# A ninth expert-weight buffer made from the modulation rows, with the router tables, the up-bias staging and the down-weight layout rearranged around it

A Trainium2 kernel in raw Bass, reviewed for correctness before it was run.

## The reference

~~~python
import jax, jax.numpy as jnp
from jax import lax
import numpy as np
D_MODEL = 1024
BATCH = 1
SEQ = 256
DEPTH = 1
GRID_W = 64
CTX_LEN = 256
N_MIXERS = 2
N_HEADS = 16
HEAD_DIM = D_MODEL // N_HEADS
NA_MAX_ROWS = 8
NA_COLS = 16
POOL_SIZES = (2, 4, 8, 16)
N_POOL_GROUPS = len(POOL_SIZES)
POOL_GROUP_DIM = D_MODEL // N_POOL_GROUPS
N_EXPERTS = 32
TOP_K = 4
D_EXPERT = D_MODEL
SWIGLU_LIMIT = 7.0
SWIGLU_ALPHA = 1.702
RMS_EPS = 1e-6
N_ATTN_LAYERS = (DEPTH + N_MIXERS - 1) // N_MIXERS
N_POOL_LAYERS = DEPTH // N_MIXERS
kernel_name = 'hybrid_natten_pool_moe_dit'
def rms_norm(x, g):
    xf = x.astype(jnp.float32)
    y = xf * lax.rsqrt(jnp.mean(xf * xf, axis=-1, keepdims=True) + RMS_EPS)
    return (y * g.astype(jnp.float32)).astype(x.dtype)
def adaln(cond, w, b):
    mod = jax.nn.silu(cond) @ w + b
    return jnp.split(mod, 6, axis=-1)
def modulate(x, g, shift, scale):
    return rms_norm(x, g) * (1 + scale) + shift
def neighbourhood_attention(q, k, v, k_ctx, v_ctx, rpb):
    B, L, H, Dh = q.shape
    rows = L // GRID_W
    kh = min(NA_MAX_ROWS, rows)
    kw = NA_COLS
    q = q * (Dh ** -0.5)
    qg = q.reshape(B, rows, GRID_W, H, Dh).transpose(1, 0, 2, 3, 4)
    kg = k.reshape(B, rows, GRID_W, H, Dh)
    vg = v.reshape(B, rows, GRID_W, H, Dh)
    r_idx = jnp.arange(rows)
    row_start = jnp.clip(r_idx - kh // 2, 0, rows - kh)
    c_idx = jnp.arange(GRID_W)
    col_start = jnp.clip(c_idx - kw // 2, 0, GRID_W - kw)
    col_win = col_start[:, None] + jnp.arange(kw)[None, :]
    dc = col_win - c_idx[:, None] + (NA_COLS - 1)
    def row_block(args):
        q_r, r, r0 = args
        k_blk = lax.dynamic_slice_in_dim(kg, r0, kh, axis=1)
        v_blk = lax.dynamic_slice_in_dim(vg, r0, kh, axis=1)
        k_win = k_blk[:, :, col_win]
        v_win = v_blk[:, :, col_win]
        dr = r0 + jnp.arange(kh) - r + (NA_MAX_ROWS - 1)
        bias = rpb[:, dr[:, None, None], dc[None, :, :]]
        s_loc = jnp.einsum('bchd,bicjhd->bhcij', q_r, k_win, preferred_element_type=jnp.float32)
        s_loc = s_loc + bias.transpose(0, 2, 1, 3)[None].astype(jnp.float32)
        s_loc = s_loc.reshape(B, H, GRID_W, kh * kw)
        s_ctx = jnp.einsum('bchd,bnhd->bhcn', q_r, k_ctx, preferred_element_type=jnp.float32)
        p = jax.nn.softmax(jnp.concatenate([s_loc, s_ctx], axis=-1), axis=-1).astype(v.dtype)
        p_loc = p[..., :kh * kw].reshape(B, H, GRID_W, kh, kw)
        p_ctx = p[..., kh * kw:]
        return (jnp.einsum('bhcij,bicjhd->bchd', p_loc, v_win)
                + jnp.einsum('bhcn,bnhd->bchd', p_ctx, v_ctx))
    o = lax.map(row_block, (qg, r_idx, row_start))
    return o.transpose(1, 0, 2, 3, 4).reshape(B, L, H * Dh)
def context_attention(q, k, v):
    B, C, H, Dh = q.shape
    s = jnp.einsum('bqhd,bkhd->bhqk', q * (Dh ** -0.5), k, preferred_element_type=jnp.float32)
    p = jax.nn.softmax(s, axis=-1).astype(v.dtype)
    return jnp.einsum('bhqk,bkhd->bqhd', p, v).reshape(B, C, H * Dh)
def multiscale_pool(h, w, b, scale):
    B, L, D = h.shape
    hf = h.astype(jnp.float32)
    csum = jnp.concatenate([jnp.zeros((B, 1, D), jnp.float32), jnp.cumsum(hf, axis=1)], axis=1)
    t = jnp.arange(L)
    diffs = []
    for g, size in enumerate(POOL_SIZES):
        sl = slice(g * POOL_GROUP_DIM, (g + 1) * POOL_GROUP_DIM)
        lo = jnp.clip(t - size // 2, 0, L)
        hi = jnp.clip(t - size // 2 + size, 0, L)
        cnt = (hi - lo).astype(jnp.float32)[None, :, None]
        mean = (csum[:, hi, sl] - csum[:, lo, sl]) / cnt
        diffs.append(mean - hf[:, :, sl])
    diff = jnp.stack(diffs, axis=2).astype(h.dtype)
    y = jnp.einsum('blgc,gcd->blgd', diff, w) + b
    return y.reshape(B, L, D) * scale
def moe(x, w_router, b_router, w_up, b_up, w_down, b_down):
    B, L, D = x.shape
    xt = x.reshape(B * L, D)
    logits = (xt @ w_router + b_router).astype(jnp.float32)
    top_v, top_i = lax.top_k(logits, TOP_K)
    top_w = jax.nn.softmax(top_v, axis=-1)
    gates = jnp.sum(jax.nn.one_hot(top_i, N_EXPERTS, dtype=jnp.float32) * top_w[..., None], axis=1)
    out = jnp.zeros((B * L, D), jnp.float32)
    for e in range(N_EXPERTS):
        hid = xt @ w_up[e] + b_up[e]
        x_glu = jnp.minimum(hid[:, :D_EXPERT], SWIGLU_LIMIT)
        x_lin = jnp.clip(hid[:, D_EXPERT:], -SWIGLU_LIMIT, SWIGLU_LIMIT)
        act = x_glu * jax.nn.sigmoid(SWIGLU_ALPHA * x_glu) * (x_lin + 1)
        y = act @ w_down[e] + b_down[e]
        out = out + gates[:, e:e + 1] * y.astype(jnp.float32)
    return out.astype(x.dtype).reshape(B, L, D)
def setup_inputs(seed: int = 0) -> dict:
    key = jax.random.key(seed)
    ks = jax.random.split(key, 20)
    f32 = jnp.float32
    D = D_MODEL
    nrm = lambda k, shape, s: jax.random.normal(k, shape, f32) * s
    return {
        'x': nrm(ks[0], (BATCH, SEQ, D), 1.0),
        'c': nrm(ks[1], (BATCH, D), 1.0),
        'ctx': nrm(ks[2], (BATCH, CTX_LEN, D), 1.0),
        'c_ctx': nrm(ks[3], (D,), 1.0),
        'ada_w': nrm(ks[4], (DEPTH, D, 6 * D), 0.5 * D ** -0.5),
        'ada_b': nrm(ks[5], (DEPTH, 6 * D), 0.02),
        'norm_g': 1.0 + nrm(ks[6], (DEPTH, 4, D), 0.05),
        'na_w_qkv': nrm(ks[7], (N_ATTN_LAYERS, D, 3 * D), D ** -0.5),
        'na_w_o': nrm(ks[8], (N_ATTN_LAYERS, D, D), D ** -0.5),
        'na_rpb': nrm(ks[9], (N_ATTN_LAYERS, N_HEADS, 2 * NA_MAX_ROWS - 1, 2 * NA_COLS - 1), 0.1),
        'pool_w': nrm(ks[10], (N_POOL_LAYERS, N_POOL_GROUPS, POOL_GROUP_DIM, POOL_GROUP_DIM), POOL_GROUP_DIM ** -0.5),
        'pool_b': nrm(ks[11], (N_POOL_LAYERS, N_POOL_GROUPS, POOL_GROUP_DIM), 0.02),
        'pool_scale': 1.0 + nrm(ks[12], (N_POOL_LAYERS, D), 0.1),
        'moe_w_router': nrm(ks[13], (DEPTH, D, N_EXPERTS), D ** -0.5),
        'moe_b_router': nrm(ks[14], (DEPTH, N_EXPERTS), 0.01),
        'moe_w_up': nrm(ks[15], (DEPTH, N_EXPERTS, D, 2 * D_EXPERT), D ** -0.5),
        'moe_b_up': nrm(ks[16], (DEPTH, N_EXPERTS, 2 * D_EXPERT), 0.02),
        'moe_w_down': nrm(ks[17], (DEPTH, N_EXPERTS, D_EXPERT, D), D_EXPERT ** -0.5),
        'moe_b_down': nrm(ks[18], (DEPTH, N_EXPERTS, D), 0.02),
    }
def reference(x, c, ctx, c_ctx, ada_w, ada_b, norm_g, na_w_qkv, na_w_o, na_rpb, pool_w, pool_b, pool_scale,
              moe_w_router, moe_b_router, moe_w_up, moe_b_up, moe_w_down, moe_b_down):
    B, L, D = x.shape
    C = ctx.shape[1]
    h_ctx = ctx
    for i in range(DEPTH):
        mixer = i % N_MIXERS
        ctx_needed = any(j % N_MIXERS == 0 for j in range(i + 1, DEPTH))
        sh1, sc1, g1, sh2, sc2, g2 = [m[:, None, :] for m in adaln(c, ada_w[i], ada_b[i])]
        if mixer == 0 or ctx_needed:
            csh1, csc1, cg1, csh2, csc2, cg2 = adaln(c_ctx, ada_w[i], ada_b[i])
            hc = modulate(h_ctx, norm_g[i, 0], csh1, csc1)
        hx = modulate(x, norm_g[i, 0], sh1, sc1)
        if mixer == 0:
            a = i // N_MIXERS
            qkv_x = (hx @ na_w_qkv[a]).reshape(B, L, 3, N_HEADS, HEAD_DIM)
            qkv_c = (hc @ na_w_qkv[a]).reshape(B, C, 3, N_HEADS, HEAD_DIM)
            q, k, v = qkv_x[:, :, 0], qkv_x[:, :, 1], qkv_x[:, :, 2]
            qc, kc, vc = qkv_c[:, :, 0], qkv_c[:, :, 1], qkv_c[:, :, 2]
            mx = neighbourhood_attention(q, k, v, kc, vc, na_rpb[a]) @ na_w_o[a]
            if ctx_needed:
                mc = context_attention(qc, kc, vc) @ na_w_o[a]
        else:
            p = i // N_MIXERS
            mx = multiscale_pool(hx, pool_w[p], pool_b[p], pool_scale[p])
            if ctx_needed:
                mc = multiscale_pool(hc, pool_w[p], pool_b[p], pool_scale[p])
        x = x + g1 * rms_norm(mx, norm_g[i, 1])
        hx2 = modulate(x, norm_g[i, 2], sh2, sc2)
        if ctx_needed:
            h_ctx = h_ctx + cg1 * rms_norm(mc, norm_g[i, 1])
            hc2 = modulate(h_ctx, norm_g[i, 2], csh2, csc2)
            f_all = moe(jnp.concatenate([hx2, hc2], axis=1), moe_w_router[i], moe_b_router[i],
                        moe_w_up[i], moe_b_up[i], moe_w_down[i], moe_b_down[i])
            fx, fc = f_all[:, :L], f_all[:, L:]
            h_ctx = h_ctx + cg2 * rms_norm(fc, norm_g[i, 3])
        else:
            fx = moe(hx2, moe_w_router[i], moe_b_router[i], moe_w_up[i], moe_b_up[i],
                     moe_w_down[i], moe_b_down[i])
        x = x + g2 * rms_norm(fx, norm_g[i, 3])
    return x
_drawn_inputs = setup_inputs
def setup_inputs(seed=0):
    import zlib
    import numpy as np
    out = dict(_drawn_inputs(seed))
    spreads = {}
    factors = {'na_rpb': 4.332, 'moe_b_up': 8.0, 'moe_b_down': 8.0, 'moe_b_router': 2.778}
    for name, (base, spread) in spreads.items():
        noise = np.random.default_rng([zlib.crc32(name.encode()), seed]).standard_normal(out[name].shape)
        drawn = base * np.exp(spread * noise) if base else spread * noise
        out[name] = __import__('jax').numpy.asarray(drawn.astype(out[name].dtype))
    for name, factor in factors.items():
        out[name] = (out[name] * factor).astype(out[name].dtype)
    return out
~~~

## The kernel before

This version passed the check below.

Parts that the change does not touch are left out, as marked.

~~~python
from contextlib import ExitStack
import concourse.bass as bass
import numpy as np
from concourse import mybir
from concourse.alu_op_type import AluOpType as ALU
F32 = mybir.dt.float32
F32R = mybir.dt.float32r
BF16 = mybir.dt.bfloat16
I32 = mybir.dt.int32
ACT = mybir.ActivationFunctionType
AX = mybir.AxisListType
P = 128
D = 1024
TOK = 256
CTX = 256
KC = D // P
HEADS, HD = 16, 64
GRID_W, ROWS, WIN = 64, 4, 16
RPB_ROWS, RPB_COLS = 15, 31
E, TOPK = 32, 4
SLOTS = 64
TWICE = (6, 14, 22)
HALVES = (2, 4, 9, 11, 17, 19, 26, 28)
HALF_SLOTS = SLOTS // 2
SMALL_SHARE = TOK * TOPK * len(HALVES) // (E - 2)
MAX_EXTRA = SMALL_SHARE // (HALF_SLOTS + 1) + (TOK * TOPK - SMALL_SHARE) // (SLOTS + 1) + 1
SECOND = E - 1
FIXED_PLACES = E - 1
PLACE_OF = [p for p in range(FIXED_PLACES) for _ in range(2 if p in TWICE else 1)] + [FIXED_PLACES]
FIXED = len(PLACE_OF) - 1
NCOL = FIXED + 1 + MAX_EXTRA + 1
EPS = 1e-6
NEG = -1.0e30
NOT_A_LOGIT = -3.0e38
LIMIT, ALPHA = 7.0, 1.702
HALF = 512
RING = 12
ADA0, QK, VV, ADA1, ADA2, WO, EXP = 0, 8, 16, 20, 28, 36, 40
PER, UPS = 6, 4
BUFS = 8
BIAS_SLOTS, BIAS_ROWS = 10, 6
def build(nc, x, c, ctx_in, c_ctx, ada_w, ada_b, norm_g, w_qkv, w_o, rpb, w_router, b_router,
          w_up, b_up, w_down, b_down, out):
    with ExitStack() as st:
        def sb(name, shape, dt=F32):
            return st.enter_context(nc.sbuf_tensor(name, shape, dt))
        def also(name, shape):
            with nc.sbuf_tensor(name, shape, F32R) as tensor:
                return tensor
        def sem(name):
            return st.enter_context(nc.semaphore(name))
        pair = [st.enter_context(nc.psum_tensor(f"pair{i}", [P, 2, HALF], F32)) for i in range(4)]
# ... lines 53 to 80 left out
        aT = v_mem[:, 2560:3072].rearrange("p (j s) -> p j s", j=4)
        y_high, y_low = v_round[:, 3072:3584], hT_low_mem[:, 512:1024]
        combT = v_round[:, 3584:3840].rearrange("p (t s) -> p t s", t=2)
        comb_gates = v_mem[:, 3840:4096]
        wr2 = v_mem[:, 3072:3328].rearrange("p (k e) -> p k e", k=KC)
        wr_shift = v_mem[:, 3328:3584].rearrange("p (k e) -> p k e", k=KC)
        part_logit = v_mem[:, 3584:3840].rearrange("p (t s) -> p t s", t=2)
        logit0, wr_sum, ident4 = v_mem[:, 3872:3904], v_mem[:, 3904:3936], v_mem[:, 3968:4000]
        scale2_col, shift2_col = v_mem[:, 3936:3944], v_mem[:, 3944:3952]
        tmp = v_mem[:, 0:2048].rearrange("p (t d) -> p t d", t=2)
        junk = v_mem[:, 2048:3072]
        mod_high, mod = [], []
        for i in range(4):
            mod_high.append(also(f"mod_high{i}", [P, D]))
            mod.append(sb(f"mod{i}", [P, D]))
        gate1, shift2, scale2, gate2 = mod
        h_high = [m[:, :].rearrange("p (k t) -> p k t", k=2) for m in mod_high]
        probs_mem = mod[2], mod[3]
        probs = [m[:, 512 * i:512 * i + 512] for m in probs_mem for i in range(2)]
        gain_high = also("gain_high", [P, D])
        gain = sb("gain", [P, D])
        adab = sb("adab", [P, 3, HALF])
        pT_high = also("pT_high", [P, 1024])
        pT_mem = sb("pT_mem", [P, 1024])
        probsT = hT_mem[:, 2048:4096].rearrange("p (u k t) -> p u k t", u=4, k=4)
        wtmp = pT_mem[:, 0:2 * GRID_W].rearrange("p (i c) -> p i c", i=2)
        grow = pT_mem[0:2 * KC, 640:768]
        crow, csig = pT_mem[0:2 * KC, 768:896], pT_mem[0:2 * KC, 896:1024]
        small = pT_mem[:, 0:12 * E].rearrange("p (i e) -> p i e", e=E)
        pick = pT_mem[:, 384:512].rearrange("p (t s) -> p t s", t=2)
        gT = pT_mem[0:E, 768:768 + TOK]
        comb = pT_mem[:, 512:768].rearrange("p (t a s) -> p t a s", t=2, a=2)
        w_high = [pT_high[:, :], gain_high[:, :]]
        ident = sb("ident", [P, P])
        ones = sb("ones", [P, P])
        before = sb("before", [P, P])
        sel = sb("sel", [P, 2, P])
        pmod = sb("pmod", [P, 1])
        slot_no = sb("slot_no", [P, 2, SLOTS])
        qcol = sb("qcol", [P, 1])
        wmask = sb("wmask", [P, GRID_W])
        neghalf = sb("neghalf", [P, 1])
        condT = sb("condT", [P, KC, 32])
        gcol = sb("gcol", [P, 2 * KC])
        ada_rows = sb("ada_rows", [2 * KC, P])
        scol, hcol = sb("scol", [P, 4, 2, 2]), sb("hcol", [P, 4, 2, 2])
        ssq = sb("ssq", [P, 4])
        ssq2 = sb("ssq2", [P, 2, 2])
        ssq3 = sb("ssq3", [P, 2])
        ssq4 = sb("ssq4", [P, 2])
        ms = sb("ms", [P, 8, 2])
        rstd = sb("rstd", [P, 8, 2])
        nmax = sb("nmax", [P, 2, 2])
        psum_p = sb("psum_p", [P, 2, 2])
        rinv = sb("rinv", [P, 2, 2])
        wr = sb("wr", [P, KC, E])
        br = sb("br", [P, E])
        bup = q_mem[0:E, :]
        xe = hT_mem[:, 0:HALF]
        bup_parts = adab[:, 0:2, :].rearrange("p g n -> p (g n)").bitcast(BF16)[0:3 * E, :]
        bup_part = hT_mem[0:E, 2048:3072].bitcast(BF16)
        bdown = extra[0:E, 2048:3072]
        rank_e, gate_e2 = small[:, 6:8, :], small[:, 4:6, :]
        rT, count, first = mod[1][0:E, 0:TOK], mod[1][0:E, 259:260], mod[1][0:E, 260:261]
        classes = mod[1][0:E, 264:266]
        heavy, small_one, my_turn, twice, over, done = (mod[1][0:E, a:a + 1] for a in range(264, 270))
        middle_turn, heavy_lead, chosen_turn, upto, left, small_lead, at_half = (mod[1][0:E, a:a + 1] for a in range(272, 279))
        more = mod[1][0:E, 280:283]
        owner_fixed, owner_over, base_over, base_fixed = (mod[1][0:E, a:a + NCOL] for a in (704, 768, 832, 896))
        owner, base, place, inside = (mod[1][0:E, a:a + NCOL] for a in (320, 384, 448, 512))
        owner3 = mod[1][0:3 * E, 576:576 + NCOL]
        bsel = mod[1][0:3 * E, 640:640 + SLOTS // 2].bitcast(BF16)
        gate_slot = sb("gate_slot", [P, 1])
        zeros = sb("zeros", [1, P + HALF], BF16)
        rank_col = sb("rank_col", [P, 2, NCOL])
        gate_col = sb("gate_col", [P, 2, NCOL])
        block_no = sb("block_no", [E, NCOL])
        whose_i = sb("whose_i", [1, NCOL], I32)
        total_i = sb("total_i", [1, 1], I32)
        turn = sb("turn", [E, NCOL])
        turn_rank = sb("turn_rank", [E, NCOL])
        middle, last_one, number = sb("middle", [E, 1]), sb("last_one", [E, 1]), sb("number", [E, 1])
        slot_in = [sem(f"slot_in{i}") for i in range(RING)]
        expert_in = [sem(f"expert_in{j}") for j in range(PER)]
# ... lines 165 to 209 left out
        def chunk_here(eng, n):
            eng.wait_ge(slot_in[n % RING], 16 * (n // RING + 1))
        def expert_chunk_here(eng, p, j):
            eng.wait_ge(expert_in[j], p * 16 + 16)
        def slot_of(n):
            return (n + 8) % RING
        def tiles(b):
            rows = HALF_SLOTS if isinstance(b, int) and b < FIXED and PLACE_OF[b] in HALVES else SLOTS
            return P // rows, rows, D * rows // P
        def expert_chunk(p, j):
            i = (PER * p + j) % BUFS
            if i == 0:
                return kT_mem[:, :]
            if i == 1:
                return tokens[:, :, :].rearrange("p a d -> p (a d)")
            return ring[:, 2 * i - 4:2 * i - 2, :].rearrange("p s n -> p (s n)")
        def proj_here(eng, i):
            if i % 8 == 7:
                eng.wait_ge(split_used, i + 1)
            else:
                eng.wait_ge(proj_done, i + 1 - i // 8)
        def step_columns(s):
            what, k = s // KC, s % KC
            if what < 2:
                return slot_of(QK + k), slice(D * what, D * what + D)
            return slot_of(VV + k // 2), slice(D * (k % 2), D * (k % 2) + D)
        def token_rows(src):
            return src[0].rearrange("(t p) d -> p t d", p=P)
        def by_row(t):
# ... lines 239 to 245 left out
        def load_bias(eng, h):
            s = h % BIAS_SLOTS
            for half in range(2):
                first = (h * RPB_ROWS + 5 - half) * RPB_COLS + 15 - (GRID_W - 1)
                src = bass.AP(rpb.tensor, first, [[1, GRID_W], [RPB_COLS, BIAS_ROWS], [1, GRID_W]])
                dst = bias[64 * half:64 * half + 64, s, :]
                eng.dma_start(dst.rearrange("p (i c) -> p i c", i=BIAS_ROWS), src).then_inc(in_bias[s], 16)
        def number_of_blocks(eng):
            eng.wait_ge(tables_ready, 1)
            return eng.value_load(total_i[0:1, 0:1], min_val=FIXED + 1, max_val=FIXED + 1 + MAX_EXTRA)
        LAST_BANKS = ((6, 7), (0, 1))
        TR_BANK = [2 + i % 6 for i in range(8)]
        BC1 = [(0, 0), (0, 1), (0, 2), (0, 3)]
        DUOS = HEADS
        MASK_AT = [5 + i for i in range(HEADS - BIAS_SLOTS)]
        BC_AT = [1, 3, 5, 7]
# ... lines 262 to 264 left out
        def _(sp):
# ... lines 266 to 281 left out
            def load(n):
                if n >= RING:
                    sp.wait_ge(ring_free, n - RING + 1)
                src = source(n)
                dst = wchunk(n)
                if len(src.shape) == 3:
                    dst = dst.rearrange("p (k n) -> p k n", k=2)
                sp.dma_start(dst, src).then_inc(slot_in[n % RING], 16)
            sp.dma_start(tokens[:, 0:2, :], token_rows(x)).then_inc(in_x, 16)
            for n in range(4):
                load(n)
            sp.dma_start(tokens[:, 2:4, :], token_rows(ctx_in)).then_inc(in_ctx, 16)
            for n in range(4, ADA1):
                load(n)
            sp.wait_ge(tr_done, 8)
            for h in range(BIAS_SLOTS):
                load_bias(sp, h)
            for n in range(ADA1, WO):
                load(n)
            for h in range(BIAS_SLOTS, HEADS):
                sp.wait_ge(bias_used, 2 * ((h - BIAS_SLOTS) // 2 + 1))
                load_bias(sp, h)
            for n in range(WO, EXP):
                load(n)
            up_2k = w_up[0].rearrange("e (j p k) n -> e j p (k n)", p=P, k=2)
            down_4k = w_down[0].rearrange("e (j u p k) n -> e j p u (k n)", u=2, p=P, k=2)
            def load_chunk(e, j, p):
                dst = expert_chunk(p, j)
                if j < UPS:
                    src = up_2k[bass.ds(e, 1), j].rearrange("a p n -> (a p) n")
                else:
                    src = down_4k[bass.ds(e, 1), j - UPS].rearrange("a p u n -> (a p) u n")
                    dst = dst.rearrange("p (u n) -> p u n", u=2)
                sp.dma_start(dst, src).then_inc(expert_in[j], 16)
            def load_expert(e, p, chunks=range(PER)):
                for j in chunks:
                    sp.wait_ge(ring_free, EXP + PER * p + j - BUFS + 1)
                    sp.wait_ge(expert_in[j], 16 * p)
                    load_chunk(e, j, p)
            for j in range(2, PER):
                sp.wait_ge(ring_free, ADA2 + 2 * (j - 2) + 2)
                load_chunk(0, j, 0)
            sp.wait_ge(s_done, DUOS)
            load_chunk(0, 0, 0)
            sp.wait_ge(bias_used, DUOS)
            load_chunk(0, 1, 0)
            for j in range(2):
                sp.wait_ge(ring_free, WO + 2 * j + 2)
                sp.wait_ge(expert_in[j], 16)
                load_chunk(SECOND, j, 1)
            load_expert(SECOND, 1, range(2, PER))
            sp.wait_ge(tables_ready, 1)
            for p in range(2, FIXED_PLACES):
                b = PLACE_OF.index(p)
                load_expert(sp.value_load(whose_i[0:1, b:b + 1], min_val=0, max_val=E - 1), p)
            last_block = number_of_blocks(sp)
            with sp.Fori(FIXED, last_block) as b:
                e = sp.value_load(whose_i[0:1, bass.ds(b, 1)], min_val=0, max_val=E - 1)
                for j in range(PER):
                    sp.wait_ge(ring_free, b * PER + (EXP + PER * (FIXED_PLACES - FIXED - 1) + j + 1))
                    load_chunk(e, j, FIXED_PLACES)
            for t in range(2):
                for i in range(2):
                    h = slice(HALF * i, HALF * i + HALF)
                    sp.wait_ge(fin_ready, 2 * t + (i + 1))
                    sp.dma_start(out[0][P * t:P * t + P, h], tmp[:, t, h]).then_inc(out_done, 16)
            sp.wait_ge(out_done, 64)
        @block.gpsimd
        def _(pool):
            g = nc.gpsimd
            n = 0
            g.memset(ones[:, :], 1.0).then_inc(pool_step, 1)
            g.memset(ident[:, :], 0.0).then_inc(pool_step, 1)
            g.memset(zeros[:, :], 0.0)
            g.memset(neghalf[:, :], -0.5).then_inc(consts, 1)
            g.iota(slot_no[:, :, :], [[0, 2], [1, SLOTS]], base=1, channel_multiplier=0,
                   allow_small_or_imprecise_dtypes=True).then_inc(consts, 1)
            pool.wait_ge(pool_step, 2)
            for j in range(4):
                pool.wait_ge(consts, 2 + j)
                g.iota(pmod[32 * j:32 * j + 32, :], [[0, 1]], base=0, channel_multiplier=1,
                       allow_small_or_imprecise_dtypes=True).then_inc(consts, 1)
            pool.wait_ge(consts, 6)
            g.iota(block_no[:, :], [[1, NCOL]], base=0, channel_multiplier=0,
                   allow_small_or_imprecise_dtypes=True).then_inc(consts, 1)
            pool.wait_ge(consts, 7)
            g.affine_select(out=ident[:, :], in_=ident[:, :], compare_op=ALU.not_equal, fill=1.0, base=0,
                            pattern=[[-1, P]], channel_multiplier=1).then_inc(consts, 1)
            g.affine_select(out=before[:, :], in_=ones[:, :], compare_op=ALU.is_gt, fill=0.0, base=0,
                            pattern=[[1, P]], channel_multiplier=-1).then_inc(consts, 1)
            def powers(k, cols):
                pool.wait_ge(ms_ready, k + 1)
                g.tensor_tensor(rstd[:, k, 0:cols], ms[:, k, 0:cols], neghalf[:, 0:1].to_broadcast([P, cols]),
                                ALU.pow).then_inc(rstd_ready, 1)
            powers(0, 2)
            powers(1, 2)
            pool.dma_start(wr[:, :, :], w_router[0].rearrange("(k p) e -> p k e", p=P)).then_inc(in_router, 16)
            pool.dma_start(br[:, :], b_router[0:1, :].to_broadcast([P, E])).then_inc(in_router, 16)
            pool.wait_ge(consts, 9)
            pool.wait_ge(rstd_ready, 2)
            for j in range(2):
                pool.wait_ge(pool_step, 2 + j)
                g.iota(qcol[64 * j:64 * j + 64, :], [[0, 1]], base=GRID_W - 1, channel_multiplier=-1,
                       allow_small_or_imprecise_dtypes=True).then_inc(pool_step, 1)
            pool.wait_ge(pool_step, 4)
            g.iota(wmask[:, :], [[1, GRID_W]], base=0, channel_multiplier=0,
                   allow_small_or_imprecise_dtypes=True).then_inc(pool_step, 1)
            pool.wait_ge(pool_step, 5)
            g.tensor_scalar(qcol[:, :], qcol[:, :], -float(WIN // 2), 0.0, ALU.add, ALU.max).then_inc(pool_step, 1)
            pool.wait_ge(pool_step, 6)
            g.tensor_scalar(qcol[:, :], qcol[:, :], float(GRID_W - WIN), 0.0, ALU.min, ALU.add).then_inc(pool_step, 1)
            pool.wait_ge(pool_step, 7)
            g.tensor_scalar(wmask[:, :], wmask[:, :], qcol[:, 0:1], None, ALU.subtract).then_inc(pool_step, 1)
            pool.wait_ge(pool_step, 8)
            g.tensor_scalar(wtmp[:, 0, :], wmask[:, :], 0.0, NEG, ALU.is_lt, ALU.mult).then_inc(pool_step, 1)
            g.tensor_scalar(wtmp[:, 1, :], wmask[:, :], float(WIN - 1), NEG, ALU.is_gt, ALU.mult).then_inc(pool_step, 1)
            pool.wait_ge(pool_step, 10)
            g.tensor_tensor(wmask[:, :], wtmp[:, 0, :], wtmp[:, 1, :], ALU.add).then_inc(pool_step, 1)
            pool.wait_ge(pool_step, 11)
            for j in range(4):
                pool.wait_ge(ctx_high, j + 1)
                g.tensor_tensor(hT_low[:, 2 * j:2 * j + 2, TOK:2 * TOK], hT[:, 2 * j:2 * j + 2, TOK:2 * TOK],
                                h_high[j][:, :, TOK:2 * TOK], ALU.subtract).then_inc(ctx_split, 1)
            def gain_row(i):
                if i == 1:
                    pool.wait_ge(split_used, 24)
                else:
                    pool.wait_ge(bc_dve, 2 * i - 2)
                pool.dma_start(gain[:, :], norm_g[0][i:i + 1, :].to_broadcast([P, D])).then_inc(in_gain, 16)
            def mask_bias(h):
                s = h % BIAS_SLOTS
                pool.wait_ge(in_bias[s], 32 * (h // BIAS_SLOTS + 1))
                rows8 = bias[:, s, :].rearrange("p (i c) -> p i c", c=GRID_W)
                g.tensor_tensor(rows8, rows8, wmask[:, :].unsqueeze(1).to_broadcast([P, BIAS_ROWS, GRID_W]),
                                ALU.add).then_inc(bias_ready, 1)
            for h in range(BIAS_SLOTS):
                mask_bias(h)
            gain_row(1)
            for m in range(DUOS):
                pool.wait_ge(sum_inv, m + 1)
                for j in range(2):
                    pr = probs[2 * (m % 2) + j]
# ... lines 424 to 434 left out
        def _(sc):
            s = nc.scalar
            sc.dma_start(crow[0:KC, :], c.rearrange("a (k p) -> (a k) p", p=P)).then_inc(in_c, 16)
            sc.dma_start(crow[KC:2 * KC, :], c_ctx.rearrange("(k p) -> k p", p=P)).then_inc(in_c, 16)
            sc.dma_start(grow[0:KC, :], norm_g[0][0:1, :].rearrange("a (k p) -> (a k) p", p=P)).then_inc(in_g0, 16)
            sc.dma_start(grow[KC:2 * KC, :], norm_g[0][2:3, :].rearrange("a (k p) -> (a k) p", p=P)).then_inc(in_g0, 16)
            sc.wait_ge(adab_zero, 1)
            for r in range(2):
# ... lines 443 to 450 left out
            for t in range(4):
                sc.wait_ge(in_x if t < 2 else in_ctx, 16)
                s.activation(kT_mem[:, D * t:D * t + D], tokens[:, t, :], ACT.Square,
                             accum_out=ssq[:, t:t + 1]).then_inc(ssq_ready, 1)
# ... lines 455 to 466 left out
            for i in range(0, 24, 2):
                proj_here(sc, i)
                if i < 8:
                    s.activation(by_row(qT[:, i, :]), backwards(bank[i % 8][:, 0:TOK]), ACT.Copy, scale=HD ** -0.5).then_inc(proj_act, 1)
                elif i < 16:
                    s.activation(kT[:, i - 8, :], bank[i % 8][:, :], ACT.Copy).then_inc(proj_act, 1)
                else:
                    s.activation(v[:, (i - 16) // 2, 0:HALF], bank[i % 8][:, :], ACT.Copy).then_inc(proj_act, 1)
            def take_shift2(i):
                sc.wait_ge(bc_done, 2 + i + 1)
                s.activation(shift2[:, HALF * i:HALF * i + HALF], bank[7][:, :], ACT.Copy).then_inc(bc_act, 1)
            def softmax_exp(m):
                sc.wait_ge(max_ready, m + 1)
# ... lines 480 to 508 left out
            def take_exp_gate(t):
                sc.wait_ge(exp_gate_in, t + 1)
                s.activation(small[:, 8 + t, :], small[:, t, :], ACT.Exp, bias=nmax[:, 0, t:t + 1]).then_inc(exp_gate, 1)
            def take_x1T(t, half):
                i = 2 * t + half
                sc.wait_ge(x1T_done, i + 1)
                s.activation(x1T[:, 4 * half:4 * half + 4, P * t:P * t + P], bank[i][:, :].rearrange("p (k t) -> p k t", k=4),
                             ACT.Copy).then_inc(x1T_ready, 1)
            def take_part_logit(t):
                sc.wait_ge(part_logit_done, t + 1)
                s.activation(part_logit[:, t, :], bank[4 + 2 * t][:, 0:P], ACT.Copy).then_inc(part_logit_ready, 1)
            sc.wait_ge(s_done, DUOS)
            sc.dma_start(x1, token_rows(x)).then_inc(in_res, 16)
            sc.dma_start(bup, b_up[0]).then_inc(in_bup, 16)
            sc.dma_start(bdown, b_down[0]).then_inc(in_bdown, 16)
            for t in range(2):
                if t == 1:
                    sc.wait_ge(ssq_ready, 7)
                for i in range(2):
                    if (t, i) != (1, 1):
                        sc.wait_ge(wo_done, 2 * t + i + 1)
                    else:
                        sc.wait_ge(ring_free, EXP)
                    s.activation(junk[:, HALF * i:HALF * i + HALF], bank[4 + 2 * t + i][:, :], ACT.Square,
                                 accum_out=ssq2[:, t, i:i + 1]).then_inc(ssq_ready, 1)
                if t == 1:
# ... lines 535 to 548 left out
            def take_xT(b):
                sc.wait_ge(xeT_done, b + 1)
                s.activation(xT, bank[3][:, :].rearrange("p (j s) -> p j s", j=4), ACT.Copy).then_inc(xT_ready, 1)
            take_xe(0)
            sc.wait_ge(gT_done, 1)
            s.activation(gT, bank[7][0:E, 0:TOK], ACT.Copy).then_inc(gT_ready, 1)
            take_xT(0)
            sc.wait_ge(rT_done, 1)
            s.activation(rT, bank[7][0:E, 0:TOK], ACT.Copy).then_inc(rT_ready, 1)
            def block_step(b, is_first=False):
                sc.wait_ge(combT_done, b + 1)
                if not is_first:
                    sc.wait_ge(combT_ready, b)
                    sc.wait_ge(y_split, b)
                s.activation(comb_gates, bank[4][:, 0:TOK], ACT.Copy, accum_out=gate_slot[:, :]).then_inc(slot_gates, 1)
                sc.wait_ge(glu_ready, b + 1)
                s.activation(sig, glu, ACT.Sigmoid, scale=ALPHA).then_inc(sig_ready, 1)
# ... lines 566 to 585 left out
        def _(ve):
            d = nc.vector
            steps = [0]
            def step(ins):
                ins.then_inc(dve_step, 1)
                steps[0] += 1
                ve.wait_ge(dve_step, steps[0])
# ... lines 593 to 623 left out
            make_turns()
            def mean_squares(k, src, cols):
                d.tensor_scalar(ms[:, k, 0:cols], src, 1.0 / D, EPS, ALU.mult, ALU.add).then_inc(ms_ready, 1)
            for part in range(2):
                ve.wait_ge(ssq_ready, 2 * part + 2)
# ... lines 629 to 633 left out
            def take_rows(g):
                ve.wait_ge(ring_free, (ADA0, ADA1, ADA2)[g] + KC)
                if g == 0:
                    ve.wait_ge(in_adab, 32)
                else:
                    ve.wait_ge(rowsT_done if g == 1 else bc_done, (1, 4)[g - 1])
                b = (0, 7, 7)[g]
                rows = adab[:, g, :]
                d.tensor_tensor(rows, bank[b][:, :], rows, ALU.add).then_inc(rows_ready, 1)
            take_rows(0)
            ve.wait_ge(gcol_ready, 1)
# ... lines 645 to 647 left out
            for part in range(2):
                d.scalar_tensor_tensor(scol[:, :, :, part], cols[:, :, 2:4, part], 1.0, gains, ALU.add, ALU.mult).then_inc(cols_ready, 1)
                d.tensor_copy(hcol[:, :, :, part], cols[:, :, 0:2, part]).then_inc(cols_ready, 1)
            ve.wait_ge(cols_ready, 4)
            ve.wait_ge(tr_act, 8)
# ... lines 653 to 657 left out
            def split_x(j):
# ... lines 659 to 661 left out
                step(d.tensor_copy(h_high[j][:, :, 0:TOK], h))
                d.tensor_tensor(hT_low[:, 2 * j:2 * j + 2, 0:TOK], h, h_high[j][:, :, 0:TOK], ALU.subtract).then_inc(x_split, 1)
            def high_ctx(j):
                ve.wait_ge(mod_dve, 4 + j + 1)
                ve.wait_ge(mod_act, 4 + j + 1)
                d.tensor_copy(h_high[j][:, :, TOK:2 * TOK], hT[:, 2 * j:2 * j + 2, TOK:2 * TOK]).then_inc(ctx_high, 1)
            def split_weights(s):
                if s < 8:
# ... lines 670 to 676 left out
                step(d.tensor_copy(w_high[s % 2], w))
                d.tensor_tensor(ring_low[:, slot, cols], w, w_high[s % 2], ALU.subtract).then_inc(w_split, 1)
            def take_projections(what):
                for i in range(8 * what + 1, 8 * what + 8, 2):
                    proj_here(ve, i)
                    if what == 0:
                        d.tensor_scalar(by_row(qT[:, i, :]), backwards(bank[i % 8][:, 0:TOK]), HD ** -0.5, None, ALU.mult).then_inc(proj_dve, 1)
                    elif what == 1:
                        d.tensor_copy(kT[:, i - 8, :], bank[i % 8][:, :]).then_inc(proj_dve, 1)
                    else:
                        d.tensor_copy(v[:, (i - 16) // 2, HALF:D], bank[i % 8][:, :]).then_inc(proj_dve, 1)
            modulate_even(0, (0, 2))
            split_x(0)
# ... lines 690 to 708 left out
            def make_gate1(i):
                ve.wait_ge(in_gain, 16)
                ve.wait_ge(bc_done, i + 1)
                h = slice(HALF * i, HALF * i + HALF)
                d.tensor_tensor(gate1[:, h], bank[7][:, :], gain[:, h], ALU.mult).then_inc(bc_dve, 1)
            def scores(m):
                p, t = m // 2, m % 2
# ... lines 716 to 950 left out
        def _(pe):
# ... lines 952 to 990 left out
            for s in range(24):
# ... lines 992 to 1000 left out
                for i in range(8):
# ... lines 1002 to 1004 left out
                    for part, (w, h) in enumerate(zip(w_parts, h_parts)):
# ... lines 1006 to 1013 left out
                        if part == 0 and i == 7 and (what == 1 or (what == 2 and k % 2 == 1)):
                            last.then_inc(ring_free, 1)
                    if i == 7:
                        last.then_inc(split_used, 1)
# ... lines 1018 to 1077 left out
            pe.wait_ge(in_rows, 64)
            tr(bank[7][:, 0:2 * KC], ada_rows[:, :], ident[0:2 * KC, 0:2 * KC]).then_inc(colsT_done, 1)
            pe.wait_ge(o_ready, HEADS // 2)
            for t in range(2):
                for i in range(2):
                    for k in range(KC):
# ... lines 1084 to 1089 left out
                        if t == 1 and i == 1 and k % 2 == 1:
                            last.then_inc(ring_free, 1)
                    if (t, i) != (1, 1):
                        last.then_inc(wo_done, 1)
# ... lines 1094 to 1096 left out
            for t in range(2):
# ... lines 1098 to 1110 left out
                for half in range(2):
                    pe.wait_ge(x1T_ready, 2 * t + half + 1)
                    for j in range(4):
                        k = 4 * half + j
# ... lines 1115 to 1126 left out
            idle_products(bank[4], 3)
            pe.wait_ge(h2_ready, 2)
            def gather(b, frees=False):
                parts, rows, cols = tiles(b)
                pe.wait_ge(pick_ready, b + 1)
                for t in range(2):
                    for n in range(parts):
                        last = mm(bank[3][rows * n:rows * n + rows, 0:cols], pick[:, t, 0:rows], h2[:, t, cols * n:cols * n + cols],
                                  start=t == 0, stop=t == 1)
                        if (t, n) == (0, 0) and frees:
                            last.then_inc(ring_free, 1)
                last.then_inc(gather_done, 1)
            def transpose_xe(b):
# ... lines 1140 to 1159 left out
            mm(bank[6][0:E, 8:10], before[0:E, 0:E], classes, start=True, stop=True)
            mm(bank[6][0:E, 10:12], ones[0:E, 0:E], classes, start=True, stop=True).then_inc(heavy_counted, 1)
            def count_extra():
                pe.wait_ge(over_ready, 1)
                mm(bank[6][0:E, 12:13], before[0:E, 0:E], over, start=True, stop=True).then_inc(first_done, 1)
            def make_tables():
                pe.wait_ge(owner_ready, 1)
# ... lines 1167 to 1175 left out
            def combine(t, b, banks=(6, 7)):
# ... lines 1177 to 1183 left out
                        mm(bank[banks[n]][:, :], gT[:, P * t:P * t + P], bdown[:, HALF * n:HALF * n + HALF],
                           start=True, stop=False)
                for part in (y_high, y_low):
                    for n in range(2):
                        last = mm(bank[banks[n]][:, :], combT[64 * n:64 * n + 64, t, :], part[64 * n:64 * n + 64, :],
                                  start=part is y_high and not is_start, stop=part is y_low)
                        if part is y_low:
                            last.then_inc(part_done, 1 + (4 if is_start and (t, n) == (0, 0) else 0))
            def nothing(start):
                return mm(bank[2][:, :], zeros[:, 0:P], zeros[:, P:P + HALF], start=start, stop=not start)
            def block_step(b, p, is_first=False, is_again=False, is_last=True):
                parts, rows, cols = tiles(b)
                def up(half, k):
                    w = expert_chunk(p, k // 2)[:, 2 * D * (k % 2):2 * D * (k % 2) + 2 * D]
                    per = KC // parts
                    r0 = rows * (k // per)
                    for n in range(parts):
                        c0 = D * half + cols * n
                        last = mm(bank[half][rows * n:rows * n + rows, 0:cols], xT[:, k % per, r0:r0 + rows],
                                  w[:, c0:c0 + cols], start=is_first and k == 0, stop=k == KC - 1)
                    return last
                def add_bias(half):
                    for n in range(parts):
                        c0 = D * half + cols * n
                        ins = mm(bank[half][rows * n:rows * n + rows, 0:cols], bsel[:, 0:rows], bup_parts[:, c0:c0 + cols],
                                 start=not is_first, stop=False)
                        if (half, n) == (0, 0) and not (is_first or is_again):
                            ins.then_inc(ring_free, 1)
                def chunk_arrived(j):
                    if not is_again:
                        expert_chunk_here(pe, place_no, j)
                def up_chunk(j):
                    chunk_arrived(j)
                    for k in (2 * j, 2 * j + 1):
                        up(0, k)
                        last = up(1, k)
                    if is_last:
                        last.then_inc(ring_free, 1)
                place_no = p if is_fixed(b) else b + (FIXED_PLACES - FIXED)
                if not is_first:
# ... lines 1224 to 1249 left out
                    for n in range(parts):
                        last = mm(bank[4][rows * n:rows * n + rows, P * t:P * t + P], comb[:, t, 0, 0:rows], ident[:, :],
                                  start=True, stop=True)
                last.then_inc(combT_done, 1)
                chunk_arrived(UPS - 1)
                up(0, KC - 2)
                up(0, KC - 1).then_inc(glu_done, 1)
                up(1, KC - 2)
                up(1, KC - 1).then_inc(lin_done, 1)
                gather(b + 1, frees=is_last)
                pe.wait_ge(act_ready, b + 1)
                for j in range(2):
                    last = tr(bank[5][:, P * j:P * j + P], act[:, j:2 * P:2], ident[:, :])
                    if j == 0 and parts > 2:
                        last.then_inc(aT_high, 1)
                last.then_inc(aT_low, 1)
                if parts == 2:
                    pe.wait_ge(slot_gates, b + 1)
                    for j in range(2):
                        last = tr(bank[4][:, P * j:P * j + P], act[:, 2 * P + j:HALF:2], ident[:, :])
                    last.then_inc(aT_high, 1)
                transpose_xe(b + 1)
                pe.wait_ge(aT_dve, b + 1)
                pe.wait_ge(aT_act, b + 1)
                if parts > 2:
                    nothing(start=True)
                for k in range(KC):
                    half, j = k // 4, k % 4
                    if j == 0:
                        chunk_arrived(UPS + half)
                    w = expert_chunk(p, UPS + half)[:, D * j:D * j + D]
                    per = KC // parts
# ... lines 1282 to 1286 left out
                    if k == 3 and is_last:
                        last.then_inc(ring_free, 1)
                if parts > 2:
                    last = nothing(start=False)
                last.then_inc(y_done, 1)
            def is_fixed(b):
                return isinstance(b, int)
            pe.wait_ge(bup_split, 1)
            for b in range(FIXED):
                p = PLACE_OF[b]
# ... lines 1297 to 1304 left out
_INS = ["x", "c", "ctx", "c_ctx", "ada_w", "ada_b", "norm_g", "na_w_qkv", "na_w_o", "na_rpb", "moe_w_router",
        "moe_b_router", "moe_w_up", "moe_b_up", "moe_w_down", "moe_b_down"]
def kernel(**inputs):
# ... lines 1308 to 1311 left out
    for name in _INS:
        a = np.ascontiguousarray(inputs[name])
        arrays[f"in_{name}"] = a
        args.append(nc.dram_tensor(f"in_{name}", a.shape, mybir.dt.from_np(a.dtype), kind="ExternalInput").ap())
    args.append(nc.dram_tensor("out_x", (1, TOK, D), F32, kind="ExternalOutput").ap())
# ... lines 1317 to 1320 left out
~~~

## The change

The change deepens the expert weight prefetch from eight to nine chunks. The ninth buffer is `late`, which merges `gate1`, `shift2`, `scale2` and `gain`, dead once the second normalised input exists. The router tables move into `hT_mem`, and the up bias is staged in a ring slot that the adaLN weights have left. Each down-weight chunk becomes one fully contiguous row group per partition, and the up-projection columns and activation transposes are permuted to match.

~~~diff
--- before.py
+++ after.py
@@ -36,9 +36,9 @@
 HALF = 512
 RING = 12
 ADA0, QK, VV, ADA1, ADA2, WO, EXP = 0, 8, 16, 20, 28, 36, 40
 PER, UPS = 6, 4
-BUFS = 8
+BUFS = 9
 BIAS_SLOTS, BIAS_ROWS = 10, 6
 def build(nc, x, c, ctx_in, c_ctx, ada_w, ada_b, norm_g, w_qkv, w_o, rpb, w_router, b_router,
           w_up, b_up, w_down, b_down, out):
     with ExitStack() as st:
@@ -89,17 +89,18 @@
         scale2_col, shift2_col = v_mem[:, 3936:3944], v_mem[:, 3944:3952]
         tmp = v_mem[:, 0:2048].rearrange("p (t d) -> p t d", t=2)
         junk = v_mem[:, 2048:3072]
         mod_high, mod = [], []
+        late_high = also("late_high", [P, 4 * D])
+        late = sb("late", [P, 4 * D])
         for i in range(4):
-            mod_high.append(also(f"mod_high{i}", [P, D]))
-            mod.append(sb(f"mod{i}", [P, D]))
+            mod_high.append(also("mod_high", [P, D]) if i == 3 else late_high[:, D * i:D * i + D])
+            mod.append(sb("mod", [P, D]) if i == 3 else late[:, D * i:D * i + D])
         gate1, shift2, scale2, gate2 = mod
-        h_high = [m[:, :].rearrange("p (k t) -> p k t", k=2) for m in mod_high]
+        h_high = [m.rearrange("p (k t) -> p k t", k=2) for m in (mod_high[0], mod_high[1], mod_high[2], mod_high[3][:, :])]
         probs_mem = mod[2], mod[3]
         probs = [m[:, 512 * i:512 * i + 512] for m in probs_mem for i in range(2)]
-        gain_high = also("gain_high", [P, D])
-        gain = sb("gain", [P, D])
+        gain_high, gain = late_high[:, 3 * D:4 * D], late[:, 3 * D:4 * D]
         adab = sb("adab", [P, 3, HALF])
         pT_high = also("pT_high", [P, 1024])
         pT_mem = sb("pT_mem", [P, 1024])
         probsT = hT_mem[:, 2048:4096].rearrange("p (u k t) -> p u k t", u=4, k=4)
@@ -109,9 +110,9 @@
         small = pT_mem[:, 0:12 * E].rearrange("p (i e) -> p i e", e=E)
         pick = pT_mem[:, 384:512].rearrange("p (t s) -> p t s", t=2)
         gT = pT_mem[0:E, 768:768 + TOK]
         comb = pT_mem[:, 512:768].rearrange("p (t a s) -> p t a s", t=2, a=2)
-        w_high = [pT_high[:, :], gain_high[:, :]]
+        w_high = [pT_high[:, :], gain_high]
         ident = sb("ident", [P, P])
         ones = sb("ones", [P, P])
         before = sb("before", [P, P])
         sel = sb("sel", [P, 2, P])
@@ -134,23 +135,24 @@
         psum_p = sb("psum_p", [P, 2, 2])
         rinv = sb("rinv", [P, 2, 2])
         wr = sb("wr", [P, KC, E])
         br = sb("br", [P, E])
-        bup = q_mem[0:E, :]
+        bup = ring[0:E, (ADA2 + 8) % RING, :]
         xe = hT_mem[:, 0:HALF]
         bup_parts = adab[:, 0:2, :].rearrange("p g n -> p (g n)").bitcast(BF16)[0:3 * E, :]
         bup_part = hT_mem[0:E, 2048:3072].bitcast(BF16)
         bdown = extra[0:E, 2048:3072]
         rank_e, gate_e2 = small[:, 6:8, :], small[:, 4:6, :]
-        rT, count, first = mod[1][0:E, 0:TOK], mod[1][0:E, 259:260], mod[1][0:E, 260:261]
-        classes = mod[1][0:E, 264:266]
-        heavy, small_one, my_turn, twice, over, done = (mod[1][0:E, a:a + 1] for a in range(264, 270))
-        middle_turn, heavy_lead, chosen_turn, upto, left, small_lead, at_half = (mod[1][0:E, a:a + 1] for a in range(272, 279))
-        more = mod[1][0:E, 280:283]
-        owner_fixed, owner_over, base_over, base_fixed = (mod[1][0:E, a:a + NCOL] for a in (704, 768, 832, 896))
-        owner, base, place, inside = (mod[1][0:E, a:a + NCOL] for a in (320, 384, 448, 512))
-        owner3 = mod[1][0:3 * E, 576:576 + NCOL]
-        bsel = mod[1][0:3 * E, 640:640 + SLOTS // 2].bitcast(BF16)
+        tables = hT_mem[:, 1024:2048]
+        rT, count, first = tables[0:E, 0:TOK], tables[0:E, 259:260], tables[0:E, 260:261]
+        classes = tables[0:E, 264:266]
+        heavy, small_one, my_turn, twice, over, done = (tables[0:E, a:a + 1] for a in range(264, 270))
+        middle_turn, heavy_lead, chosen_turn, upto, left, small_lead, at_half = (tables[0:E, a:a + 1] for a in range(272, 279))
+        more = tables[0:E, 280:283]
+        owner_fixed, owner_over, base_over, base_fixed = (tables[0:E, a:a + NCOL] for a in (704, 768, 832, 896))
+        owner, base, place, inside = (tables[0:E, a:a + NCOL] for a in (320, 384, 448, 512))
+        owner3 = tables[0:3 * E, 576:576 + NCOL]
+        bsel = tables[0:3 * E, 640:640 + SLOTS // 2].bitcast(BF16)
         gate_slot = sb("gate_slot", [P, 1])
         zeros = sb("zeros", [1, P + HALF], BF16)
         rank_col = sb("rank_col", [P, 2, NCOL])
         gate_col = sb("gate_col", [P, 2, NCOL])
@@ -221,8 +223,10 @@
             if i == 0:
                 return kT_mem[:, :]
             if i == 1:
                 return tokens[:, :, :].rearrange("p a d -> p (a d)")
+            if i == 8:
+                return late[:, :]
             return ring[:, 2 * i - 4:2 * i - 2, :].rearrange("p s n -> p (s n)")
         def proj_here(eng, i):
             if i % 8 == 7:
                 eng.wait_ge(split_used, i + 1)
@@ -303,33 +307,33 @@
                 load_bias(sp, h)
             for n in range(WO, EXP):
                 load(n)
             up_2k = w_up[0].rearrange("e (j p k) n -> e j p (k n)", p=P, k=2)
-            down_4k = w_down[0].rearrange("e (j u p k) n -> e j p u (k n)", u=2, p=P, k=2)
+            down_4k = w_down[0].rearrange("e (j p k) n -> e j p (k n)", p=P, k=4)
             def load_chunk(e, j, p):
-                dst = expert_chunk(p, j)
-                if j < UPS:
-                    src = up_2k[bass.ds(e, 1), j].rearrange("a p n -> (a p) n")
-                else:
-                    src = down_4k[bass.ds(e, 1), j - UPS].rearrange("a p u n -> (a p) u n")
-                    dst = dst.rearrange("p (u n) -> p u n", u=2)
-                sp.dma_start(dst, src).then_inc(expert_in[j], 16)
+                src = (up_2k[bass.ds(e, 1), j] if j < UPS else down_4k[bass.ds(e, 1), j - UPS])
+                sp.dma_start(expert_chunk(p, j), src.rearrange("a p n -> (a p) n")).then_inc(expert_in[j], 16)
             def load_expert(e, p, chunks=range(PER)):
                 for j in chunks:
                     sp.wait_ge(ring_free, EXP + PER * p + j - BUFS + 1)
                     sp.wait_ge(expert_in[j], 16 * p)
                     load_chunk(e, j, p)
-            for j in range(2, PER):
+            sp.wait_ge(ring_free, ADA2 + 1)
+            sp.dma_start(bup, b_up[0]).then_inc(in_bup, 16)
+            for j in range(3, PER):
                 sp.wait_ge(ring_free, ADA2 + 2 * (j - 2) + 2)
                 load_chunk(0, j, 0)
             sp.wait_ge(s_done, DUOS)
             load_chunk(0, 0, 0)
             sp.wait_ge(bias_used, DUOS)
             load_chunk(0, 1, 0)
+            sp.wait_ge(bup_split, 1)
+            load_chunk(0, 2, 0)
             for j in range(2):
                 sp.wait_ge(ring_free, WO + 2 * j + 2)
                 sp.wait_ge(expert_in[j], 16)
                 load_chunk(SECOND, j, 1)
+            sp.wait_ge(h2_ready, 2)
             load_expert(SECOND, 1, range(2, PER))
             sp.wait_ge(tables_ready, 1)
             for p in range(2, FIXED_PLACES):
                 b = PLACE_OF.index(p)
@@ -406,9 +410,9 @@
                 if i == 1:
                     pool.wait_ge(split_used, 24)
                 else:
                     pool.wait_ge(bc_dve, 2 * i - 2)
-                pool.dma_start(gain[:, :], norm_g[0][i:i + 1, :].to_broadcast([P, D])).then_inc(in_gain, 16)
+                pool.dma_start(gain, norm_g[0][i:i + 1, :].to_broadcast([P, D])).then_inc(in_gain, 16)
             def mask_bias(h):
                 s = h % BIAS_SLOTS
                 pool.wait_ge(in_bias[s], 32 * (h // BIAS_SLOTS + 1))
                 rows8 = bias[:, s, :].rearrange("p (i c) -> p i c", c=GRID_W)
@@ -518,9 +522,8 @@
                 sc.wait_ge(part_logit_done, t + 1)
                 s.activation(part_logit[:, t, :], bank[4 + 2 * t][:, 0:P], ACT.Copy).then_inc(part_logit_ready, 1)
             sc.wait_ge(s_done, DUOS)
             sc.dma_start(x1, token_rows(x)).then_inc(in_res, 16)
-            sc.dma_start(bup, b_up[0]).then_inc(in_bup, 16)
             sc.dma_start(bdown, b_down[0]).then_inc(in_bdown, 16)
             for t in range(2):
                 if t == 1:
                     sc.wait_ge(ssq_ready, 7)
@@ -1192,21 +1195,27 @@
             def nothing(start):
                 return mm(bank[2][:, :], zeros[:, 0:P], zeros[:, P:P + HALF], start=start, stop=not start)
             def block_step(b, p, is_first=False, is_again=False, is_last=True):
                 parts, rows, cols = tiles(b)
+                def up_out(half, n):
+                    out_ = bank[half][rows * n:rows * n + rows, 0:cols]
+                    return out_ if parts == 2 else out_.rearrange("p (c j) -> p c j", j=2)
+                def up_columns(w, half, n):
+                    c0 = D * half + HALF * (n if parts == 2 else n // 2)
+                    if parts == 2:
+                        return w[:, c0:c0 + HALF]
+                    return w[:, c0:c0 + HALF].rearrange("p (c u j) -> p u c j", u=2, j=2)[:, n % 2, :, :]
                 def up(half, k):
                     w = expert_chunk(p, k // 2)[:, 2 * D * (k % 2):2 * D * (k % 2) + 2 * D]
                     per = KC // parts
                     r0 = rows * (k // per)
                     for n in range(parts):
-                        c0 = D * half + cols * n
-                        last = mm(bank[half][rows * n:rows * n + rows, 0:cols], xT[:, k % per, r0:r0 + rows],
-                                  w[:, c0:c0 + cols], start=is_first and k == 0, stop=k == KC - 1)
+                        last = mm(up_out(half, n), xT[:, k % per, r0:r0 + rows], up_columns(w, half, n),
+                                  start=is_first and k == 0, stop=k == KC - 1)
                     return last
                 def add_bias(half):
                     for n in range(parts):
-                        c0 = D * half + cols * n
-                        ins = mm(bank[half][rows * n:rows * n + rows, 0:cols], bsel[:, 0:rows], bup_parts[:, c0:c0 + cols],
+                        ins = mm(up_out(half, n), bsel[:, 0:rows], up_columns(bup_parts, half, n),
                                  start=not is_first, stop=False)
                         if (half, n) == (0, 0) and not (is_first or is_again):
                             ins.then_inc(ring_free, 1)
                 def chunk_arrived(j):
@@ -1258,16 +1267,16 @@
                 up(1, KC - 1).then_inc(lin_done, 1)
                 gather(b + 1, frees=is_last)
                 pe.wait_ge(act_ready, b + 1)
                 for j in range(2):
-                    last = tr(bank[5][:, P * j:P * j + P], act[:, j:2 * P:2], ident[:, :])
+                    last = tr(bank[5][:, P * j:P * j + P], act[:, j:HALF:4] if parts == 2 else act[:, j:2 * P:2], ident[:, :])
                     if j == 0 and parts > 2:
                         last.then_inc(aT_high, 1)
                 last.then_inc(aT_low, 1)
                 if parts == 2:
                     pe.wait_ge(slot_gates, b + 1)
                     for j in range(2):
-                        last = tr(bank[4][:, P * j:P * j + P], act[:, 2 * P + j:HALF:2], ident[:, :])
+                        last = tr(bank[4][:, P * j:P * j + P], act[:, 2 + j:HALF:4], ident[:, :])
                     last.then_inc(aT_high, 1)
                 transpose_xe(b + 1)
                 pe.wait_ge(aT_dve, b + 1)
                 pe.wait_ge(aT_act, b + 1)
~~~

## The check

The check is the build for the chip, then a run in the instruction-level simulator with its race detector on. The run must end, and the outputs must be finite and agree with the reference within bounds. The ways it can end:

A. it passes
B. a data race: two accesses to the same memory (SBUF, PSUM or DRAM) that nothing orders, a PSUM bank conflict among them
C. a semaphore race: a wait that different increments can meet, or an increment or clear that is not ordered with a wait and can change what the wait sees
D. deadlock or hang: instructions wait on each other for ever, whether the build finds the cycle, the simulator stops, or the run times out
E. NaN or inf turns up in an output or on the way
F. wrong values: finite, but they differ from the reference by more than the check allows
G. a read of memory that was never written or still holds another tile's data, or an access out of bounds
H. the build refuses the kernel: no space, an operand or instruction that the hardware rules do not allow, or a check of the builder such as low-precision accumulation
I. the chip stops the program with an error

## The review, before the run

**Down-weight permutation (largest numeric risk).** `"e (j p k) n -> e j p (k n)", k=4` puts feature 512·half + 4p + j at partition p, column block j.
- Full blocks (`parts == 2`): `act[:, j:HALF:4]` gives 4p + j for j = 0, 1, and `act[:, 2 + j:HALF:4]` gives j = 2, 3. Each has 128 columns. The partition half supplies 512·n. This matches.
- Half blocks (`parts == 4`): `up_columns` picks feature 512·(n//2) + 4c + 2(n%2) + j, and `up_out` writes it at column 2c + j. `act[:, j:2 * P:2]` then yields 512·(n//2) + 4p + 2(n%2) + j. Step k of the down product pairs n = k//2 with j = k%2, so it needs 512·(k//4) + 4p + k%4. The two are equal.
- `add_bias` uses the same `up_out` and `up_columns`, and both the GLU and the linear half go through them. The elementwise work between is order-free.
- Shapes are [32,128,2] out and [128,128,2] moving, N = 256. The output is still contiguous in one bank, and the moving operand keeps contiguous pairs.

**Buffer rotation.** Chunk g sits in slot g % 9 and waits `EXP + PER * p + j - BUFS + 1`, which is exactly the release of g − 9.
- Place 1 uses slots 6, 7, 8, 0, 1, 2. Its first two chunks wait for 38 and 40, which free ring slots 8–11.
- Place 31 starts at g = 186, slot 6. The `Fori` wait asks for the release of 180 + j, which is stricter than the needed 177 + j. Later trips wait for the previous use of the same place.
- PE increments per place are unchanged: three in `up_chunk`, one in `gather`, one at k == 3, one in the next `add_bias`.

**Up bias in the ring.** (28 + 8) % 12 = 0, so `bup` is ring slot 0, free at `ring_free` ≥ 29. `load_chunk(0, 2, 0)` writes slots 0–1 only after `sp.wait_ge(bup_split, 1)`, and the earlier wait for 36 covers slot 1. The PE uses the same count before it reads all three bias parts, so reading `bup` should be over by then. `in_bup` still has one DMA adding 16. Nothing visible before `bup_split` needs an expert chunk, so SP's new wait closes no cycle.

**`late` as slot 8.** Its first expert write is place 1, j = 2, where `ring_free` ≥ 40 alone says nothing about the modulation rows. The added `sp.wait_ge(h2_ready, 2)` is what protects them. `gate1` feeds x1, and `scale2` and `shift2` feed h2, so both are in that chain. `gate2` keeps its own tensor `mod`, since the final step needs it.
The doubtful read is `gain` for `gate2`. Its vector instruction is not shown, and it must precede the h2 work. The third gain row is fetched once `bc_dve` reaches 4, and the wait for the output projection is a natural place for it.

**Tables in `hT_mem[:, 1024:2048]`.** `xe` ends at 512, and `bup_part` and `probsT` start at 2048. The projections have long finished, and routing results depend on the logits. Any x1T or attention output kept there would be consumed first. A persistent block buffer hidden in this range would clash; nothing visible does. `make_turns()` runs early, but its named results (`turn`, `turn_rank`, `middle`) have their own tensors.

**Allocation.** `late` (16 KiB) plus `mod` (4 KiB) equals the former five 4 KiB rows. `also` still allocates and releases immediately before the matching `sb`, so `late_high` overlays `late` and `mod_high` overlays `mod`. The new access patterns are sliced and rearranged like existing ones. Early uses of `gain_high`, `h_high` and `probs` keep their order.

**DMA.** Source and destination are both [128, 4096]; `expert_in[j]` still has one transfer outstanding.

Least trusted place: whether every reader of `late`, `gain` above all, precedes the second `h2_ready`. After that comes the unseen occupancy of `hT_mem`.

A 0.68, B 0.13, C 0.02, D 0.03, E 0.01, F 0.06, G 0.02, H 0.04, I 0.01

Forecast: A.

## The result

The version passed the check. It also gave the right result on a Trainium2 chip.

## Which parts matter

Each of these was run through the same check:

- the change without its part at lines 225 to 321 (from `return ring[:, 2 * i - 4:2 * i - 2, :].rearrange("p s n -> p (s n)")`) of the kernel before: was refused by the build ("IndexError: slice (Some(12), Some(14), None) for dimension 1 is out of range [0, 12] for [128, 12, 2048] /   line 337, in _: load_expert(SECOND, 1, range(2, PER)) /   line 322, in load_expert: load_chunk(e, j, p)")
- the change without its part at lines 328 to 410 (from `for j in range(2):`) of the kernel before: deadlocked ("DeadlockException: Deadlock detected! / simulate(): machine quiescent with 51 timeline(s) still parked — deadlock: /   core 0 I-181: parked on SemWait { wait: SyncWait { sync_type: semaphore, id: 114, ant_name: Some("expert_in2"), wait_mode: sem_ge_imm, wait_value: Some(16), wait_reg: None }, receive_overhead_ns: 0 }")

## Why

The change holds because `late` and the ring slot of `bup` gained waits for their new tenants, because the tables moved to columns where no printed tenant clashes, and because the weight permutation is mirrored on both sides of the down product.

**Slot 8, `late`.** The first expert chunk in it is place 1, j = 2, since (6 + 2) % 9 = 8. The run without the part from line 225 confirms this. Without the `if i == 8` return, the build fails on `slice (Some(12), Some(14), None)` inside `load_expert(SECOND, 1, range(2, PER))`.

For that chunk, `EXP + PER * p + j - BUFS + 1` is 40 + 6 + 2 − 9 + 1 = 40. That count is reached when the output-projection weights are released, which does not show that the modulation rows have been read. `sp.wait_ge(h2_ready, 2)` closes the gap for the rows that feed h2; the `gain` read for `gate2` is under Not settled. By the code, dropping that wait alone would leave the count of 40, the wait on `expert_in[2]` and SP's earlier waits such as `bup_split` before the overwrite, and no printed line places any of these after the last read of the rows (not run).

`gate2` keeps its own `mod` tensor and is not in `late`.

**Tables.** `bsel` feeds every `add_bias`, so it lives through all blocks. The tables therefore had to leave `mod[1]`, which is now part of `late`. Their new home is `hT_mem[:, 1024:2048]`. NCOL is 56, so the last table ends at 896 + 56 = 952, inside 1024. `xe` ends at 512, and `bup_part` starts at 2048.

**Up bias.** `bup` is ring slot (28 + 8) % 12 = 0, taken after `sp.wait_ge(ring_free, ADA2 + 1)`. Place 0's chunk 2 covers ring slots 0 and 1, so it was taken out of the early loop, now `range(3, PER)`. It is loaded after `sp.wait_ge(bup_split, 1)`.

The run without the part from line 328 lost that load while the shortened loop stayed, so nothing raised `expert_in2` for place 0. In code order, SP reaches `sp.wait_ge(expert_in[j], 16 * p)` with p = 1, j = 2, ahead of the load that would raise the same semaphore. PE's `expert_chunk_here` for place 0, chunk 2 also needs 16. The message shows a wait for 16 on `expert_in2`, but does not say which of the two instructions I-181 is. The increment is missing, so no ring of waits is needed for the hang.

That run removed the `bup_split` and `h2_ready` waits along with the load. It therefore does not show what either wait does alone.

**Rotation.** Chunk g waits for the release of g − 9. The loop for place 31 starts at FIXED = 34, where its wait is 204 + 17 + j = 221 + j against a needed 218 + j. Each later trip adds 6 and waits for the previous use of the same buffers.

**Down layout.** Column block j of a chunk at partition p now holds feature 512·half + 4p + j.
- Full blocks transpose `act[:, j:HALF:4]` and `act[:, 2 + j:HALF:4]`, which gives exactly these rows.
- Half blocks place feature 512·(n//2) + 4c + 2(n%2) + j at column 2c + j. `act[:, j:2 * P:2]` therefore matches step k with n = k//2 and j = k%2.
- `add_bias` uses the same `up_columns`. Permuting the weights without the bias would have added the wrong bias in half blocks (not run).

**Not settled.** The instruction that reads `gain` for `gate2`, and those that read `bup` and raise `bup_split`, are in lines left out. That the reads end before the overwrites rests on the clean race detector and the correct values, not on a printed line. The pairing of step k with n and j in the down product is also in lines left out; the old layout implies it. The same holds for other tenants of `hT_mem` columns 1024 to 2048.

## On a chip

The version also gave the right result on a Trainium2 chip, so the new access patterns and the reuse of `late` held there at least in that run. A simulator pass says nothing certain about speed: the half blocks now read up-weight columns in pairs with a step of four, and no timing is shown. The Trainium skill's SBUF page ties bandwidth to hits within 16-byte lines, but gives no figure for this pattern.

## The review in hindsight

The forecast was right. The deciding step was the one on `late`: it computed that "`ring_free` ≥ 40 alone says nothing about the modulation rows" and found the added `sp.wait_ge(h2_ready, 2)`. The build error of the first part-run confirms that place 1, j = 2 is the first use of slot 8.

The derivation of 512·(n//2) + 4c + 2(n%2) + j settled the numeric risk for half blocks as far as the printed lines go.

The review named the `gain` reader and the unseen tenants of `hT_mem` as least trusted and kept 0.13 for a race. That was fair, since neither is visible.

One thin spot is that it treated the tables' move only as a question of whether the new place is free. It did not say that staying in `mod[1]` would have put the long-lived `bsel` under the expert weights.

## What to carry to other kernels

When a prefetch ring gains a buffer made from older tensors, compute the wait value of the first chunk that lands there. Ask whether that count covers the last reader of the old contents, or whether a separate wait is needed. When one load is moved out of a loop, check that each semaphore still gets all its increments: here, shortening the loop without the later load hung the kernel on `expert_in2`. When a weight layout is permuted, write the feature index for every operand of the contraction and for the bias, once for each block shape.
